# A change to a kernel

A Trainium2 kernel in Tile. Each change is traced through the code before it is run; then its result is given, and at the end why.

## The inputs

From the reference program:

~~~python
D_MODEL = 1024
BATCH = 1
SEQ = 1024
DEPTH = 1
DEC_BATCH = 1
DEC_SEQ = 512
PAST_LEN = 128
HEAD_DIM = 64
A_HEADS = D_MODEL // 128
A_KV_HEADS = 2
A_GROUP = A_HEADS // A_KV_HEADS
B_HEADS = D_MODEL // 128
D_FF = 4 * D_MODEL
GRID_W = 64
Q_BLOCK = 128
NA_WIN_ROWS = 8
NA_WIN_COLS = 16
ROPE_THETA = 10000.0
AXIS_ROPE_DIM = HEAD_DIM // 2
EPS = 1e-6
NEG_INF = -1e30
A_Q_W = A_HEADS * HEAD_DIM
A_KV_W = A_KV_HEADS * HEAD_DIM
B_W = B_HEADS * HEAD_DIM
W_IN_SPLITS = (A_Q_W, A_KV_W, A_KV_W, B_W, B_W, B_W, D_MODEL, D_MODEL)
W_IN_COLS = sum(W_IN_SPLITS)
kernel_name = "gated_gqa_axialrope_natten_encoder"
_drawn_inputs = setup_inputs
def setup_inputs(seed: int = 0) -> dict:
    key = jax.random.key(seed)
    ks = jax.random.split(key, 16)
    f32 = jnp.float32
    nrm = lambda k, shape, s: jax.random.normal(k, shape, f32) * s
    return {
        "x_prompt": nrm(ks[0], (BATCH, SEQ, D_MODEL), 1.0),
        "x_sample": nrm(ks[1], (DEC_BATCH, DEC_SEQ, D_MODEL), 1.0),
        "norm_mix_g": 1.0 + nrm(ks[2], (DEPTH, D_MODEL), 0.02),
        "w_in": nrm(ks[3], (DEPTH, D_MODEL, W_IN_COLS), D_MODEL ** -0.5),
        "a_q_norm_g": 1.0 + nrm(ks[4], (DEPTH, HEAD_DIM), 0.02),
        "a_k_norm_g": 1.0 + nrm(ks[5], (DEPTH, HEAD_DIM), 0.02),
        "b_rel_pos_bias": nrm(ks[6], (DEPTH, B_HEADS, 2 * NA_WIN_ROWS - 1, 2 * NA_WIN_COLS - 1), 0.1),
        "w_proj_a": nrm(ks[7], (DEPTH, A_Q_W, D_MODEL), A_Q_W ** -0.5),
        "w_proj_b": nrm(ks[8], (DEPTH, B_W, D_MODEL), B_W ** -0.5),
        "w_out": nrm(ks[9], (DEPTH, D_MODEL, D_MODEL), D_MODEL ** -0.5),
        "norm_mlp_g": 1.0 + nrm(ks[10], (DEPTH, D_MODEL), 0.02),
        "w_mlp_up": nrm(ks[11], (DEPTH, D_MODEL, D_FF), D_MODEL ** -0.5),
        "w_mlp_down": nrm(ks[12], (DEPTH, D_FF, D_MODEL), D_FF ** -0.5),
        "norm_final_g": 1.0 + nrm(ks[13], (D_MODEL,), 0.02),
    }
def setup_inputs(seed=0):
    import zlib
    import numpy as np
    out = dict(_drawn_inputs(seed))
    spreads = {}
    factors = {'norm_mix_g': 8.0,
     'a_q_norm_g': 8.0,
     'a_k_norm_g': 8.0,
     'b_rel_pos_bias': 6.806,
     'norm_mlp_g': 9.531,
     'norm_final_g': 7.466}
    for name, (base, spread) in spreads.items():
        noise = np.random.default_rng([zlib.crc32(name.encode()), seed]).standard_normal(out[name].shape)
        drawn = base * np.exp(spread * noise) if base else spread * noise
        out[name] = __import__('jax').numpy.asarray(drawn.astype(out[name].dtype))
    for name, factor in factors.items():
        out[name] = (out[name] * factor).astype(out[name].dtype)
    return out
~~~

## The kernel

This version passes the check below. Parts that the changes do not touch are left out, as marked.

~~~python
from contextlib import ExitStack
from functools import partial
import numpy as np
import concourse.bass as bass
import concourse.tile as tile
from concourse import mybir
from concourse.masks import make_identity
from concourse._compat import with_exitstack
F32 = mybir.dt.float32
F32R = mybir.dt.float32r
BF16 = mybir.dt.bfloat16
F16 = mybir.dt.float16
AF = mybir.ActivationFunctionType
ALU = mybir.AluOpType
AX = mybir.AxisListType
P = 128
D = 1024
NC8 = D // P
HD = 64
# ... lines 20 to 24 left out
VTOP = 60000.0
# ... lines 26 to 45 left out
class Fill:
    def __init__(self):
        self.work = []
    def add(self, gen):
# ... lines 50 to 61 left out
def encoder(ctx: ExitStack, tc: tile.TileContext, xs, outs, w):
    nc = tc.nc
    dram = ctx.enter_context(tc.tile_pool(name="dram", bufs=1, space=bass.MemoryType.DRAM))
    cst = ctx.enter_context(tc.tile_pool(name="cst", bufs=1))
    sml = ctx.enter_context(tc.tile_pool(name="sml", bufs=8))
    mix = ctx.enter_context(ExitStack())
    edge = ctx.enter_context(tc.tile_pool(name="edge", bufs=1, side="right"))
    edge_t = edge.tile([P, 24], F32, name="edge_t")
    nc.vector.memset(edge_t, 0.0)
    right = ctx.enter_context(ExitStack())
    s8r = right.enter_context(tc.tile_pool(name="s8r", bufs=NRIGHT, side="right"))
    rawp = mix.enter_context(tc.tile_pool(name="rawp", bufs=3))
    sgp = mix.enter_context(tc.tile_pool(name="sgp", bufs=2))
# ... lines 75 to 80 stand in the diff
        pbig.clear()
        pbig[n] = bigs.enter_context(tc.tile_pool(name=f"pbig{n}", bufs=4 // n, space=bass.MemoryType.PSUM))
    set_bigs(2)
    hd = dram.tile([NTOK, D], F32, name="hd")
    hnd = dram.tile([NTOK, D], F32, name="hnd")
    def phase(name, bufs=2):
        return tc.tile_pool(name=name, bufs=bufs, reuse_waits="tile")
    def slot(shape, dt, name, left=False):
        return (s8l if left else s8r).tile(shape, dt, tag="s8", name=name)
    def slot_left(shape, dt, name):
        return slot(shape, dt, name, True)
    def mm(name):
        return pmm.tile([P, 512], F32, tag="mm", name=name)
# ... lines 94 to 99 left out
    mhalf = cst.tile([P, 8], F32, name="mhalf")
    svs = cst.tile([P, 40], F32, name="svs")
    nc.vector.memset(mhalf, -0.5)
# ... lines 103 to 106 left out
    CW = 16.0 / VTOP**2
    ones = sc[:, 192 : 192 + P]
    def take_weight_scale(pt, q, by, inv):
        nc.vector.tensor_scalar(q, pt, 1e-36, None, op0=ALU.max)
        nc.gpsimd.tensor_tensor(by, q, mhalf[:, 0:1], op=ALU.pow)
        nc.gpsimd.tensor_scalar(inv, q, by, 1.0, op0=ALU.mult, op1=ALU.mult)
    def all_rows(pt, ones, cols, pin=False):
        for i, c in enumerate(cols):
            op = nc.tensor.matmul(pt, ones, c, start=(i == 0), stop=(i == len(cols) - 1))
            if pin:
                tc.keep_in_program_order(op)
    def up_raw(raw, fb, i):
        return nc.sync.dma_start(
            raw,
            w["w_mlp_up"][0][i * 512 : (i + 1) * 512, fb * FB : (fb + 1) * FB].rearrange("(k p) c -> p k c", p=P),
        )
    def first_scales():
        nc.gpsimd.memset(svs[:, 14:15], -1.0)
        for fb in range(3):
            for i in range(2):
                raw = rawp.tile([P, 1024], F32, tag="raw", name=f"rawt{fb}_{i}")
# ... lines 128 to 131 left out
        for fb in range(3):
            yield
            pt = mm(f"fs{fb}")[:, 0:1]
# ... lines 135 to 137 left out
    def row_bcast(dst, src, n, rep=1):
        return nc.sync.dma_start(dst, bass.AP(tensor=src.tensor, offset=src.offset, ap=[[0, P], [0, rep], [1, n]]))
    def setup_tables():
        gq = sgp.tile([P, 512], F32, tag="sg", name="gq", bufs=2)[:, 0:HD].rearrange("p (o d) -> p o d", o=1)
# ... lines 142 to 149 left out
        g8 = sgp.tile([P, 512], F32, tag="sg", name="g8", bufs=2)[0:NC8, 0:P]
        nc.scalar.dma_start(g8, bass.AP(tensor=src.tensor, offset=src.offset, ap=[[P, NC8], [1, P]]))
        ones = sgp.tile([P, 512], F32, tag="sg", name="ones", bufs=2)[0:1, 0:P]
        tc.keep_in_program_order(nc.vector.memset(ones, 1.0))
        return row, g8, ones
    def first_norm(xt, gb, row, g8, ones, pool, nm):
        warm_up(6)
        pt = big("grow")
# ... lines 158 to 165 left out
        tc.keep_in_program_order(nc.scalar.activation(xn, xt, AF.Square, accum_out=ss[:, 0:1]))
# ... lines 167 to 180 left out
    def warm_up(n):
        pt = big("warm")
        for i in range(n):
            nc.tensor.transpose(pt[:, i % 8 * P : (i % 8 + 1) * P], ident, ident)
    def value_scales(pool):
        gc = pool.tile([P, 8], F32, tag="gc", name="gc", bufs=1)
        src = w["norm_mix_g"]
# ... lines 188 to 193 left out
        def load(b):
            off, nh, kb = blocks[b]
            ncol = P if nh == 2 else 256
            raw = rawp.tile([P, 1024], F32, tag="raw", name=f"rawvs{b}")
# ... lines 198 to 205 left out
        for b, (off, nh, kb) in enumerate(blocks):
            rv = raws[b]
            dst = top[:, 0:2, :] if nh == 2 else top[:, 2 + b // 3, kb * 4 : kb * 4 + 4]
            nc.vector.tensor_reduce(
                dst.rearrange("p h k -> p k h") if nh == 2 else dst,
                rv.rearrange("p k (h d) -> p k h d", d=HD) if nh == 2 else rv,
                axis=AX.X,
# ... lines 213 to 222 left out
        nc.vector.tensor_reduce(svs[:, 8:12], top, axis=AX.X, op=ALU.add)
        yield
        pt = mm("vs")[:, 0:4]
        nc.tensor.matmul(pt, ones, svs[:, 8:12], start=True, stop=True)
        nc.vector.tensor_scalar(svs[:, 4:8], pt, 1e-30, None, op0=ALU.add)
        nc.vector.reciprocal(svs[:, 0:4], svs[:, 4:8])
        nc.vector.tensor_scalar(svs[:, 4:8], svs[:, 4:8], 1.0 / PSC, None, op0=ALU.mult)
    pads = []
    def load_pad():
        pad = sgp.tile([P, 512], F32, tag="sg", name="pad", bufs=2)[0:24, :].rearrange("p (h c) -> p h c", h=8)
# ... lines 233 to 241 left out
    def rstd(ss, n, width, name, pin=False):
        m = sml.tile([P, 8], F32, tag="ms", name=f"ms_{name}")
        op = nc.vector.tensor_scalar(m[:, :n], ss, 1.0 / width, EPS, op0=ALU.mult, op1=ALU.add)
        if pin:
            tc.keep_in_program_order(op)
        r = sml.tile([P, 8], F32, tag="rs", name=f"rs_{name}")
        nc.gpsimd.tensor_tensor(r[:, :n], m[:, :n], mhalf[:, :n], op=ALU.pow)
        return r
    def split(hi, lo, src, pin=False):
        op = nc.scalar.activation(hi, src, AF.Copy)
        if pin:
            tc.keep_in_program_order(op)
        n = src.shape[1]
        cut = [0, n // 2, n] if n % 2 == 0 else [0, n]
        for a, b in zip(cut, cut[1:]):
# ... lines 257 to 262 stand in the diff
            if pin:
                tc.keep_in_program_order(op)
    def warm_table(func, after, nm):
# ... lines 266 to 273 stand in the diff
        res = []
        v = src.rearrange("(k p) c -> p k c", p=P)
        hi = lo = None
        for k0 in range(0, nk, kp):
            kn = min(kp, nk - k0)
            raw = rawp.tile([P, 1024], F32, tag="raw", name=f"raw_{name}_{k0}")
            rv = raw.rearrange("p (k c) -> p k c", c=ncol)[:, :kn, :]
            op = nc.sync.dma_start(rv, v[:, k0 : k0 + kn, off : off + ncol])
            if pin:
# ... lines 283 to 297 stand in the diff
                hold.append(cut)
            for i in range(kn):
                res.append((hi[:, kk + i, :], lo[:, kk + i, :]))
        return res
    pending = []
    def flush(pin=False):
        while pending:
            op = pending.pop(0)()
            if pin:
                tc.keep_in_program_order(op)
    def norm_load(x, tt, pool, nm, bufs=2, pin=False):
        xt = pool.tile([P, D], F32, tag="xt", name=f"xt{nm}", bufs=bufs)
        op = nc.sync.dma_start(xt, x[tt * P : (tt + 1) * P, :])
        if pin:
            tc.keep_in_program_order(op)
        return xt
    def norm_tile(src, gb, pool, nm, tag="xn", bufs=2, pin=False, between=None):
        xn = pool.tile([P, D], F32, tag=tag, name=f"xn{nm}", bufs=bufs)
        ss = sml.tile([P, 8], F32, tag="ss", name=f"ss{nm}")
        op = nc.scalar.activation(xn, src, AF.Square, accum_out=ss[:, 0:1])
        if pin:
            tc.keep_in_program_order(op)
        r = rstd(ss[:, 0:1], 1, D, nm, pin)
        if between is not None:
            between()
        op = nc.vector.scalar_tensor_tensor(xn, src, r[:, 0:1], gb, op0=ALU.mult, op1=ALU.mult)
        if pin:
            tc.keep_in_program_order(op)
        return xn
    def norm_to(xn, src, gb, nm):
        ss = sml.tile([P, 8], F32, tag="ss", name=f"ss{nm}")
        nc.scalar.activation(xn, src, AF.Square, accum_out=ss[:, 0:1])
# ... lines 330 to 332 left out
    def transpose_tile(xn, dest, j, nm, pin=False, between=()):
        pt = big(f"pt{nm}")
        for c in range(NC8):
            nc.tensor.transpose(pt[:, c * P : (c + 1) * P], xn[:, c * P : (c + 1) * P], ident)
        view = [
            (
                pt[:, q * 512 : (q + 1) * 512].rearrange("p (c t) -> p c t", t=P),
# ... lines 340 to 344 left out
        for src, hi, lo in view:
# ... lines 346 to 348 left out
        for i, (src, hi, lo) in enumerate(view):
# ... lines 350 to 358 left out
    def open_bb():
        bbs.append(ctx.enter_context(tc.tile_pool(name="bb", bufs=7, side="right", reuse_waits="tile")))
# ... lines 361 to 368 left out
    def pair_t(nm, j, tiles, B, banks, tmp):
# ... lines 370 to 382 left out
        def lo(i, src, eng=nc.vector):
# ... lines 384 to 405 left out
    class Trunk:
# ... lines 407 to 418 left out
        def stat(self, tt, pool, xt, pin=False, xn=None):
# ... lines 420 to 427 left out
        def scale(self, st, gb):
# ... lines 429 to 438 left out
        def p0_first(self, xn, gcol, between):
            hi, lo = self.xhl[0] = new_hl(f"x{self.N}_0", (True, self.NB == 1))
# ... lines 441 to 460 left out
    def run(tr, nxt, first):
        N, x, T, NT, NB = tr.N, tr.x, tr.T, tr.NT, tr.NB
# ... lines 463 to 465 left out
        ND = 4 if NB == 2 else 0
        NP = NT - ND
# ... lines 468 to 472 left out
        def gate(goff, dst, c0=0, c1=NC8):
            nxt_w = load_cols(win, goff + c0 * P, P, f"g{N}_{goff}_{c0}")
            yield
            for c in range(c0, c1):
                wg = nxt_w
                held = []
                if c + 1 < c1:
                    nxt_w = load_cols(win, goff + (c + 1) * P, P, f"g{N}_{goff}_{c + 1}", hold=held)
                for tb in range(NB):
# ... lines 482 to 490 left out
                    sg = sgp.tile([P, 512], F32, tag="sg", name=f"sg{nm}", bufs=2)
# ... lines 492 to 494 left out
        def finish_o(o, n, dst, pool, nm, inv=None):
# ... lines 496 to 501 left out
                b = sgp.tile([P, 512], F32, tag="sg", name=f"ot_{nm}", bufs=2)[0:HD, :]
# ... lines 503 to 510 left out
                raw = rawp.tile([P, 1024], F32, tag="raw", name=f"rawq{N}_{g}_{kb}")
# ... lines 512 to 519 left out
            raw = rawp.tile([P, 1024], F32, tag="raw", name=f"rawkv{N}_{g}")
# ... lines 521 to 529 left out
        def load_v(g, alloc, pin=False, hold=None):
# ... lines 531 to 535 left out
        for g in range(2):
            with phase(f"phR{N}_{g}") as ph:
# ... lines 538 to 564 left out
                        raw = rawp.tile([P, 1024], F32, tag="raw", name=f"rawq{N}_{g}_{kb}")
# ... lines 566 to 575 left out
                    raw = rawp.tile([P, 1024], F32, tag="raw", name=f"rawkv{N}_{g}")
# ... lines 577 to 690 left out
                for tt in range(NT):
# ... lines 692 to 743 left out
                    def rotate(tt, nm, z, zq, r, rt, pin):
# ... lines 745 to 755 left out
                        if ND:
                            if tt >= NP:
                                hi, lo = vpl[:, tt - NP, 0, :], vpl[:, tt - NP, 1, :]
                            else:
                                hi, lo = vhl[:, tt, 0:HD], vhl[:, tt, HD:P]
                            sv = svs[:, g : g + 1]
# ... lines 762 to 820 left out
            with phase(f"phA{N}_{g}") as ph:
                units = [(h, qb) for h in range(4) for qb in range(NB)]
                PP, PT = {}, {}
                inv = svs[:, 4 + g : 5 + g] if ND else None
                def s_tile(u, j):
# ... lines 826 to 836 left out
                    p = ph.tile([P, T], F32, tag="P", name=f"p{nm}", bufs=2 if ND else 8)
# ... lines 838 to 848 left out
                    hl = ph.tile([P, 2, ND * P], F16, tag="H", name=f"hl{nm}", bufs=2)
# ... lines 850 to 861 left out
                def turn(u, kc):
                    h, qb = u
                    pt = mm(f"pT{N}_{g}_{h}_{qb}_{kc}")
                    k0 = kc * P
# ... lines 866 to 869 left out
                    lo = ph.tile([P, 512], F32R, tag="ptl", name=f"ptl{N}_{g}_{h}_{qb}_{kc}", bufs=nb)
# ... lines 871 to 890 left out
                for j in range(4):
                    s_tile(units[0], j)
                    fill.pull(3 if ND else 2)
                queue = []
                for ui, u in enumerate(units):
                    h, qb = u
                    if first:
# ... lines 898 to 900 left out
                        if g == 0 and ui == 2:
                            early["v"] = load_v(1, slot)
                    nxt_u = units[ui + 1] if ui + 1 < len(units) else None
                    sdone, tn, dn = 0, 0, NP
                    for i in range(NT):
                        if ND:
# ... lines 907 to 909 left out
                        if turns and not (ND and i == 0):
                            queue.append((u, i if not ND else tn, turn(u, i if not ND else tn)))
                            tn += 1
                        for _ in range(scores if nxt_u is not None else 0):
                            s_tile(nxt_u, sdone)
                            sdone += 1
                        fill.pull(1 if NB == 1 or i % 4 < 3 else 0)
                        if ND and i == 0:
                            queue.append((u, 0, turn(u, 0)))
                            tn = 1
                        if vals is None:
                            if len(queue) > 2:
                                pv(*queue.pop(0))
                            continue
# ... lines 924 to 927 left out
                            dn += 1
                fill.drain()
                for item in queue:
                    pv(*item)
# ... lines 932 to 949 stand in the diff
                    hold.append(cut)
# ... lines 951 to 965 stand in the diff
                    p_ = mm(f"ppa{N}_{c}_{tb}")
                    cs = slice(tb * 512, tb * 512 + 512)
                    za = pool.tile([P, 512], F32, tag="za", name=f"za{N}_{c}_{tb}", bufs=2)
                    nc.sync.dma_start(za, zg[0][c * P : (c + 1) * P, cs])
                    for k in range(4):
                        mm3(p_, wp[k][0], wp[k][1], oA[k][:, 0, cs], oA[k][:, 1, cs], k == 0, k == 3)
                        if k < 3:
                            yield
                    nc.vector.scalar_tensor_tensor(
# ... lines 975 to 980 stand in the diff
        nq = rows * 16
        set_bigs(1)
        with phase(f"phB{N}") as ph:
            JN = 3 - halves
# ... lines 985 to 987 left out
            def prep(h):
# ... lines 989 to 991 left out
                v = slot([P, 4, rows // 4, P], F32R if JN == 2 else F16, f"vs{N}_{h}")
# ... lines 993 to 1001 left out
            def load_qk(pr, hold=None):
                return (
                    load_cols(win, 768 + pr * P, P, f"bq{N}_{pr}", hold=hold),
                    load_cols(win, 1280 + pr * P, P, f"bk{N}_{pr}", hold=hold),
                )
            def qkproj(pr, wqk, dest):
                wq, wk = wqk
                qT = slot([P, 2, T], F32R, f"qB{N}_{pr}")
                kT = [slot([P, 2, T], F32R, f"kB{N}_{pr}_{e}") for e in range(2)]
                dest[pr] = (qT, kT)
                for tb in range(NB):
                    cs = slice(tb * 512, tb * 512 + 512)
                    pq = mm(f"pqb{N}_{pr}_{tb}")
# ... lines 1015 to 1055 left out
            def s_unit(u):
                h, js = u
                p = ph.tile([P, 2, nkey], F32, tag="pb", name=f"pb{N}_{h}_{js[0]}", bufs=2)
# ... lines 1059 to 1061 left out
                for x, (j, hf) in enumerate((j, hf) for j in js for hf in range(halves)):
# ... lines 1063 to 1086 left out
                    nc.vector.tensor_tensor_reduce(
                        out=sb, in0=so, in1=bm, op0=ALU.add, op1=ALU.min, scale=-1.0, scalar=3e38,
                        accum_out=nm_[:, x : x + 1],
# ... lines 1090 to 1118 left out
            def t_unit(u):
# ... lines 1120 to 1124 left out
                hl = ph.tile([P, 4, 2, 1, P], F32R, tag="bh", name=f"bh{nm}", bufs=2)
                pt = mm(f"ptb{nm}")
# ... lines 1127 to 1135 left out
            def v_unit(u):
                h, js = u
                nm = f"{N}_{h}_{js[0]}"
                hl = PT.pop(u)
                o = mm(f"ob{nm}")
                if halves == 2:
                    ov = o.rearrange("p (i h q) -> p i h q", i=2, h=2)
                    seq = [
                        (ov[:, :, a:b, :], kc, js[0], hl[:, kc, :, a:b, :], n == 0, n == 3)
                        for n, (kc, a, b) in enumerate([(1, 0, 2), (2, 0, 2), (0, 0, 1), (3, 1, 2)])
                    ]
                else:
                    ov = o.rearrange("p (x i q) -> p x i q", x=2, i=2)
                    seq = [
                        (ov[:, x], kc, j, hl[:, 2 * x + kc, :, 0, :], kc == 0, kc == 1)
# ... lines 1151 to 1153 left out
                for dst, kc, j, part, first_, last_ in seq:
                    nc.tensor.matmul(
                        dst, strips[h][:, j, kc, :], part, start=first_, stop=last_, skip_group_check=True
                    )
                ps = slice(64 * (h % 2), 64 * (h % 2) + 64) if h >= 6 else slice(0, 64)
                t = ph.tile([HD, 512], F32, tag="ot", name=f"ot_B{nm}", bufs=1)
                b = ph.tile([P, 512], F32, tag="os", name=f"os_B{nm}", bufs=2)[ps]
                if JN == 1:
                    nc.scalar.activation(t, o[HD:P], AF.Copy, scale=svs[HD:P, 6 + h // 4 : 7 + h // 4])
                    nc.vector.scalar_tensor_tensor(
                        b, o[0:HD], svs[0:HD, 6 + h // 4 : 7 + h // 4], t, op0=ALU.mult, op1=ALU.add
                    )
                else:
                    nc.scalar.activation(t, o[HD:P], AF.Copy)
                    nc.vector.tensor_tensor(b, o[0:HD], t, op=ALU.add)
                if halves == 2:
                    b0, b1 = b[:, 0:256], b[:, 256:512]
                    def place(t_):
                        return t_[:, js[0] * 256 : js[0] * 256 + 256]
                else:
                    bv = b.rearrange("p (x i q) -> p x i q", x=2, i=2)
                    b0, b1 = bv[:, :, 0, :], bv[:, :, 1, :]
                    def place(t_):
                        v = t_.rearrange("p (j q) -> p j q", q=P)
                        return v[:, 1:3] if js[0] == 1 else v[:, 0:4:3]
                nc.gpsimd.tensor_tensor(b0, b0, b1, op=ALU.add)
                if h < 6:
# ... lines 1181 to 1193 stand in the diff
            prep(0)
            fill.add(gate(3328, zg[1]))
            wqk = load_qk(0)
            fill.pull(1)
            for _ in qkproj(0, wqk, qk):
# ... lines 1199 to 1202 left out
            per = 2 * len(groups)
# ... lines 1204 to 1206 left out
            for i in range(n + LS + LV):
                if NB == 1:
# ... lines 1209 to 1213 left out
                if i < n:
# ... lines 1215 to 1218 left out
                    if i % per == (6 if JN == 1 else 2) and i + 2 < n:
                        while held:
                            held.pop(0)()
                        qp = qkproj(i // per + 1, wqk, qk)
                        for _ in range(NC8):
                            next(qp)
                    if i % per == per - 1 and qp is not None:
# ... lines 1226 to 1233 left out
                if i % per == 0 and i // per < 3:
                    wqk = load_qk(i // per + 1, held)
                if i == n - (6 if first else 9):
                    pa = proj_a(ph, held)
                    next(pa)
                if i == n - (4 if JN == 2 else 8):
                    fill.drain()
                    fill.add(pa)
                if qp is not None and NB == 2:
# ... lines 1243 to 1251 left out
        set_bigs(2)
        mgs = {}
        with phase(f"phG{N}") as ph:
            oX = load_o(1) + oX3
            wos = [None, None]
# ... lines 1257 to 1263 stand in the diff
                    r = rawp.tile([P, 1024], F32, tag="raw", name=f"hn0_{t}")
                    nc.sync.dma_start(r, hnd[t * P : (t + 1) * P, :])
                    res.append(r)
                    if between:
                        between.pop(0)()
                return res
            xr_of = {}
            def rows_late(tt):
                xr = ph.tile([P, D], F32, tag="k4", name=f"xr{N}_1_{tt}", bufs=4)[:, 0:512]
                op = nc.sync.dma_start(xr, x[tt * P : (tt + 1) * P, 512:1024])
                if tt == NT - 1:
                    tc.keep_in_program_order(op)
                xr_of[tt] = xr
            def pool_wp(shape, dt, name):
                return ph.tile(shape, dt, tag="k4", name=name, bufs=4)
            def pool_wo(shape, dt, name):
                parts.append(name)
                if len(parts) <= 6:
                    return slot(shape, dt, name, nxt is None and len(parts) > 4)
                return ph.tile(shape, dt, tag="wo", name=name, bufs=2)
            fsc = first_scales() if not first else iter(())
# ... lines 1285 to 1296 stand in the diff
                    nc.sync.dma_start(zs_of[tb], zg[1][c * P : (c + 1) * P, tb * 512 : tb * 512 + 512])
                    pp_of[tb] = mm(f"ppb{nm}")
                todo = [(tb, k) for tb in range(NB) for k in range(4)]
                if c == 0:
                    todo.sort(key=lambda e: e[1] == 3)
                for tb, k in todo:
                    mv = [oX[k][:, i, tb * 512 : tb * 512 + 512] for i in range(2)]
                    mm3(pp_of[tb], wp[k][0], wp[k][1], mv[0], mv[1], k == 0, k == 3)
                    if k < 3:
# ... lines 1306 to 1317 stand in the diff
            gb = gb[:, 0]
            if first:
                nc.vector.tensor_reduce(svs[:, 16:17], gb, axis=AX.X, op=ALU.max, apply_absolute_value=True)
                nc.vector.tensor_scalar(
                    svs[:, 17:18], svs[:, 16:17], 1e-30, 4.0 * D**0.5 / VTOP, op0=ALU.add, op1=ALU.mult
                )
                nc.vector.reciprocal(svs[:, 16:17], svs[:, 17:18])
            nc.scalar.activation(gb, gb, AF.Copy, scale=svs[:, 16:17])
            gn = None
            if nxt is not None:
# ... lines 1328 to 1331 left out
            for half in range(2):
                wo = wos[half]
                hc = slice(half * 512, half * 512 + 512)
                for tt in range(NT):
# ... lines 1336 to 1339 left out
                    later = half == 1 and nxt is None and tb == 1
                    if later:
                        if tt not in xr_of:
                            rows_late(tt)
                        xr = xr_of.pop(tt)
                    else:
                        xr = tmp_zs(f"xr{nm}")
                        nc.sync.dma_start(xr, x[tt * P : (tt + 1) * P, hc])
                    ht = hs_[tt // 2][:, tt % 2, :] if tb == 0 else None
                    if ht is None and half == 1 and not later:
                        ht = ph.tile([P, D], F32, tag="k4", name=f"ht{nm}", bufs=4)
                        nc.sync.dma_start(ht[:, 0:512], hd[rows_, 0:512])
                    if half == 1 and nxt is not None and tt == 0:
                        for t_ in (0, 1, 2, 3):
                            if t_ < 2:
                                xa[t_] = ph.tile([P, D], F32, tag="k4", name=f"xa{N}_{t_}", bufs=4)
                            else:
                                xa[t_] = rawp.tile([P, D], F32, tag="raw", name=f"xa{N}_{t_}")
                            nc.sync.dma_start(xa[t_], nxt.x[t_ * P : (t_ + 1) * P, :])
                        ahead.append((0, norm_tile(xa[0], gn, ph, f"n{N}_0", "k4", 4)))
                    if half == 0 and NB == 1:
                        if tt == 0:
                            both = [big(f"op{N}_{i}") for i in range(2)]
                            o4 = [b_[:, q * 512 : q * 512 + 512] for b_ in both for q in range(2)]
                        todo = [(k, i) for k in range(NC8) for i in range(4)] if tt == 0 else []
                        o = o4[tt]
                    else:
                        o = mm(f"op{nm}")
# ... lines 1368 to 1378 left out
                            k == NC8 - 1,
                        )
                    if half == 1 and nxt is not None and tt + 1 < NT:
                        ahead.append((tt + 1, norm_tile(xa[tt + 1], gn, ph, f"n{N}_{tt + 1}", "k4", 4, True)))
# ... lines 1383 to 1389 stand in the diff
                            (nc.scalar if half == 1 else nc.gpsimd).dma_start(hd[rows_, hc], ht[:, hc])
                        elif half == 1:
# ... lines 1392 to 1401 stand in the diff
                        if later:
                            late_norms.append(r0)
                        else:
                            hn = norm_tile(ht, gb, ph, f"h{nm}", "k4", 4)
                            nc.gpsimd.dma_start(hnd[rows_, :], hn)
                        if nxt is None:
                            if tt == 2:
                                hn_t = hn_raw(0)
                            if tt == 3:
                                right.close()
                                open_bb()
                                a11 = sgp.tile([P, 4, P], F32, tag="sg", name="a11", bufs=2)
# ... lines 1414 to 1416 left out
                            if 3 <= tt <= 5:
                                j = tt - 3
                                if j == 2:
                                    a0 = B0["rest", 0]
                                    nc.scalar.activation(a0[:, 0], a11, AF.Copy, scale=col(0))
                                    nc.vector.scalar_tensor_tensor(
                                        a0[:, 1], a11, col(0), a0[:, 0], op0=ALU.mult, op1=ALU.subtract
                                    )
                                    first_a0.append(a0)
                                both = [big(f"pt0_{j}_{i}") for i in range(2)]
                                banks = [b_[:, q * 512 : q * 512 + 512] for b_ in both for q in range(2)]
                                pair_t(f"0_{j}", j, hn_t, B0, banks, tmp_zs)
                                if j < 2:
                                    early = [lambda: [rows_late(t) for t in (5, 6)], lambda: rows_late(7)]
# ... lines 1431 to 1436 stand in the diff
        bb = bbs[0]
        kh = ms.enter_context(phase("kh", 16))
        k4 = ms.enter_context(phase("k4", 8))
        k2 = ms.enter_context(phase("k2", 14))
        ps = ms.enter_context(tc.tile_pool(name="ps", bufs=8, space=bass.MemoryType.PSUM, reuse_waits="tile"))
# ... lines 1442 to 1458 left out
        def bank(name):
            return ps.tile([P, 512], F32, tag="ps", name=name)
        def t2(name, shape=(P, 512), dt=F32):
            return k2.tile(list(shape), dt, tag="k2", name=name)
        def raw4(name):
            return rw.tile([P, D], F32, tag="rw", name=name)
        def cut(hi, lo, src):
            nc.scalar.activation(hi, src, AF.Copy)
            nc.vector.tensor_tensor(lo, src, hi.bitcast(F32), op=ALU.subtract)
        def cut16(hi, lo, src, by):
            nc.scalar.activation(hi, src, AF.Copy, scale=by)
            nc.vector.scalar_tensor_tensor(lo, src, by, hi, op0=ALU.mult, op1=ALU.subtract)
        def row_sums(raw, n, nm):
            junk = t2(f"sq{nm}", (P, 1024), BF16)
            nc.scalar.activation(junk, raw, AF.Square, accum_out=col(n))
        def chunk_scale(fb):
            raw = raw_up[0, fb]
            n = 48 + 2 * (fb % 8)
            def take():
                pt = bank(f"sc{fb}")[:, 0:1]
# ... lines 1479 to 1489 left out
        def down_load(n):
            g, i, r_ = n // 4 % NG, n % 4, n // 16
            raw = as_rows(spare[n % 5])
            W_S.dma_start(raw, wd_v[r_, g, :, i, :])
            to_sum.append(lambda: row_sums(raw, 128 + n, f"wd{n}"))
        def down_scale(src, by):
            def top():
                nc.vector.tensor_reduce(col(173), src, axis=AX.X, op=ALU.max)
            def take():
                pt = bank(f"sw{by}")[:, 0:1]
# ... lines 1500 to 1511 left out
        INV = {"d": 170, "r": 171}
# ... lines 1513 to 1544 left out
        gl, hl = [], {}
# ... lines 1546 to 1570 left out
        def up_steps(st, ops):
            nm = f"{st[0]}_{st[1]}"
            raw = raw_up.pop(st)
# ... lines 1574 to 1602 left out
        def up(st, A, B, side):
# ... lines 1604 to 1611 left out
            def prod(out, i, bi, more):
                for k in range(4):
                    mm3(
# ... lines 1615 to 1621 left out
                        pin=True,
# ... lines 1623 to 1863 left out
        def h_load(b, half):
            for q in (2 * b, 2 * b + 1):
                hc = slice(half * 512, half * 512 + 512)
# ... lines 1867 to 1871 left out
        def final(t):
# ... lines 1873 to 1875 left out
            dst = outs[0][t * P : (t + 1) * P, :] if t < 4 else outs[1][(t - 4) * P : (t - 3) * P, :]
# ... lines 1877 to 1900 left out
        def final_last(o, e, t, before):
# ... lines 1902 to 1913 left out
            by = col(INV["r"])
# ... lines 1915 to 1926 left out
        def final_scale(t, h, y, width):
            s_ = early[t]
            dst = outs[1][(t - 4) * P : (t - 3) * P, :]
# ... lines 1930 to 1942 left out
        def gain(o, b, half, j):
            t = b * NTB + j
            h = hs[t // 3][:, t % 3, half * 512 : half * 512 + 512]
            by = col(INV["r"])
# ... lines 1947 to 1956 left out
        for i, (p, g, j) in enumerate(order):
# ... lines 1958 to 1970 left out
            fresh = acc[j] is None
            if fresh:
                acc[j] = bank(f"dn{p}_{j}")
            if i + 1 == len(order):
                hi, lo = a_hl.pop((p, g, j))
                e = bank(f"dne{p}_{j}")[:, 0:256]
                for out, c0 in ((acc[j][:, 0:256], 0), (e, 256)):
                    for k in range(4):
                        t = b_hl[p, g][k]
                        mm3(
                            out, hi[:, k, :], lo[:, k, :], t[:, 0, c0 : c0 + 256], t[:, 1, c0 : c0 + 256],
# ... lines 1982 to 2004 left out
                if p == 7:
                    todo.append(lambda t=NTB + j: final_half(t))
                if p == 2:
                    scales = final_rest(NTB + j, 512 if j + 2 < NTB else 256)
# ... lines 2009 to 2014 stand in the diff
    t = np.arange(n)
    inv = np.float32(10000.0) ** (-np.arange(0, 32, 2, dtype=np.float32) / np.float32(32))
    ang = np.concatenate(
        [(t // GRID_W).astype(np.float32)[:, None] * inv, (t % GRID_W).astype(np.float32)[:, None] * inv], axis=-1
# ... lines 2019 to 2039 left out
_WEIGHTS = [
    "norm_mix_g", "w_in", "a_q_norm_g", "a_k_norm_g", "b_rel_pos_bias", "w_proj_a", "w_proj_b",
    "w_out", "norm_mlp_g", "w_mlp_up", "w_mlp_down", "norm_final_g",
]
_OUTS = [(1, 1024, 1024), (1, 512, 1024)]
def kernel(**inputs):
# ... lines 2046 to 2049 left out
    def given(name, a):
        a = np.ascontiguousarray(a)
        arrays[f"in_{name}_dram"] = a
        return nc.dram_tensor(f"in_{name}_dram", a.shape, mybir.dt.from_np(a.dtype), kind="ExternalInput").ap()
# ... lines 2054 to 2059 left out
    outs = [nc.dram_tensor(f"out_{i}_dram", s, F32, kind="ExternalOutput").ap() for i, s in enumerate(_OUTS)]
# ... lines 2061 to 2064 left out
~~~

## The check

Each version is built for the chip and then run in the instruction-level simulator with its race detector on. The run must end, and the outputs must be finite and agree with the reference within bounds. A version can fail by a data race, a semaphore race, a deadlock, NaN or inf, wrong values, a read of memory that it has not written, or a refusal by the build. The simulator fills memory that was never written with NaN and refuses most reads of bytes that still belong to an earlier tile. Tile gives a tile its slot at its first write; tiles of one tag take their slots in the order in which the code first writes them, while other ready work may be reordered; a deadlock over slots is found when the kernel is built.

## Change 1, to the kernel above

~~~diff
--- before.py
+++ after.py
@@ -75,6 +75,7 @@
     s8l = mix.enter_context(tc.tile_pool(name="s8l", bufs=NLEFT))
     pmm = mix.enter_context(tc.tile_pool(name="pmm", bufs=4, space=bass.MemoryType.PSUM))
     bigs = mix.enter_context(ExitStack())
+    jk = mix.enter_context(ExitStack())
     pbig = {}
     def set_bigs(n):
         bigs.close()
@@ -257,6 +258,47 @@
             op = nc.vector.tensor_tensor(lo[:, a:b], src[:, a:b], hi[:, a:b].bitcast(F32), op=ALU.subtract)
             if pin:
                 tc.keep_in_program_order(op)
+    def split16(hi, lo, src, by):
+        nc.scalar.activation(hi, src, AF.Copy, scale=by)
+        n = src.shape[1]
+        cut = [0, n // 2, n] if n % 2 == 0 else [0, n]
+        if len(src.shape) == 4:
+            parts = [(x[:, :, j] for x in (lo, src, hi)) for j in range(src.shape[2])]
+        else:
+            parts = [(x[:, a:b] for x in (lo, src, hi)) for a, b in zip(cut, cut[1:])]
+        for lo_, src_, hi_ in parts:
+            nc.vector.scalar_tensor_tensor(lo_, src_, by, hi_, op0=ALU.mult, op1=ALU.subtract)
+    def sv(n):
+        return svs[:, n : n + 1]
+    junk = []
+    def square_of(raw, n):
+        nc.scalar.activation(junk[0][:, 0 : raw.shape[1]], raw, AF.Square, accum_out=edge_t[:, n : n + 1])
+    SQ = {"w_proj_a": 0, "w_proj_b": 8, "w_out": 16}
+    WBY = {"w_proj_a": 20, "w_proj_b": 21, "w_out": 22}
+    def project_scales():
+        on = sgp.tile([P, 512], F32, tag="sg", name="won", bufs=2)[:, 0:P]
+        nc.gpsimd.memset(on, CW)
+        e3 = edge_t.rearrange("p (w n) -> p w n", n=8)
+        nc.vector.tensor_reduce(svs[:, 26:29], e3, axis=AX.X, op=ALU.add)
+        pt = mm("wsc")[:, 0:3]
+        nc.tensor.matmul(pt, on, svs[:, 26:29], start=True, stop=True)
+        nc.vector.tensor_scalar(svs[:, 26:29], pt, 1e-16, None, op0=ALU.max)
+        nc.gpsimd.tensor_tensor(svs[:, 20:23], svs[:, 26:29], mhalf[:, 0:3], op=ALU.pow)
+        nc.gpsimd.tensor_tensor(svs[:, 26:29], svs[:, 26:29], svs[:, 20:23], op=ALU.mult)
+        def scaled(dst, a, by):
+            nc.gpsimd.tensor_scalar(dst, a, by, 1.0, op0=ALU.mult, op1=ALU.mult)
+        for br in range(2):
+            nc.vector.tensor_tensor(sv(23 + br), sv(2 * br), sv(2 * br + 1), op=ALU.min)
+            nc.vector.reciprocal(sv(30 + br), sv(23 + br))
+            scaled(sv(30 + br), sv(30 + br), sv(26 + br))
+        nc.vector.reciprocal(sv(32), sv(31))
+        nc.vector.tensor_tensor(sv(33), sv(30), sv(31), op=ALU.add)
+        nc.vector.tensor_scalar(sv(34), sv(33), VTOP * 512**0.5 / 4.0, None, op0=ALU.mult)
+        nc.vector.reciprocal(sv(35), sv(34))
+        scaled(sv(36), sv(30), sv(32))
+        scaled(sv(37), sv(31), sv(35))
+        nc.gpsimd.tensor_scalar(sv(37), sv(37), 0.5, 1.0, op0=ALU.mult, op1=ALU.mult)
+        scaled(sv(38), sv(34), sv(28))
     def mm3(out, ah, al, bh, bl, start, stop, pin=False, **kw):
         for n, (a, b) in enumerate(((ah, bh), (ah, bl), (al, bh))):
             op = nc.tensor.matmul(out, a, b, start=start and n == 0, stop=stop and n == 2, **kw)
@@ -266,8 +308,10 @@
         d = sml.tile([P, 4], F32, tag="wt", name=f"wt{nm}", bufs=2)[:, 0:1]
         nc.scalar.activation(d, after, func)
     win = w["w_in"][0]
-    def load_cols(src, off, ncol, name, alloc=None, pin=False, hold=None):
+    def load_cols(src, off, ncol, name, alloc=None, pin=False, hold=None, of=None):
         alloc = alloc or slot
+        pair = of is not None and of[0]
+        WT = F16 if pair else F32R
         kp = 1024 // ncol
         per = 2048 // ncol
         nk = src.shape[0] // P
@@ -283,15 +327,22 @@
                 tc.keep_in_program_order(op)
             if nk * ncol * 2 <= 2048:
                 if hi is None:
-                    both = alloc([P, 2, nk, ncol], F32R, f"w_{name}")
+                    both = alloc([P, 2, nk, ncol], WT, f"w_{name}")
                     hi, lo = both[:, 0], both[:, 1]
                 kk = k0
             else:
                 if k0 % per == 0:
-                    hi = alloc([P, min(per, nk), ncol], F32R, f"wh_{name}_{k0}")
-                    lo = alloc([P, min(per, nk), ncol], F32R, f"wl_{name}_{k0}")
+                    hi = alloc([P, min(per, nk), ncol], WT, f"wh_{name}_{k0}")
+                    lo = alloc([P, min(per, nk), ncol], WT, f"wl_{name}_{k0}")
                 kk = k0 % per
-            cut = partial(split, hi[:, kk : kk + kn, :], lo[:, kk : kk + kn, :], rv, pin)
+            args = (hi[:, kk : kk + kn, :], lo[:, kk : kk + kn, :], rv)
+            if pair:
+                cut = partial(split16, *args, sv(WBY[of[1]]))
+            else:
+                cut = partial(split, *args, pin)
+                if of is not None:
+                    n = SQ[of[1]] + of[2] + k0 // kp
+                    square_of(rv.rearrange("p k c -> p (k c)"), n)
             if hold is None:
                 cut()
             else:
@@ -932,18 +983,20 @@
         aside.close()
         mA = {}
         wp_b = []
+        OT = F16 if ND else F32R
         oX3 = []
         def load_o(br, hold=None):
             parts = []
             for k in range(4 - br):
                 raw = rawp.tile([P, 1024], F32, tag="raw", name=f"rawo{N}_{br}_{k}")
                 nc.sync.dma_start(raw[:, :T], (oad, obd)[br][k * P : (k + 1) * P, :])
-                t = slot([P, 2, T], F32R, f"oX{N}_{br}_{k}", first and br + k == 0)
+                t = slot([P, 2, T], OT, f"oX{N}_{br}_{k}", first and br + k == 0)
                 if br == 0:
-                    cut = partial(split, t[:, 0, :], t[:, 1, :], raw[:, :T])
+                    args = (t[:, 0, :], t[:, 1, :], raw[:, :T])
                 else:
                     hl = [t[:, i, :].rearrange("p (r j c) -> p r j c", j=4, c=16) for i in range(2)]
-                    cut = partial(split, hl[0], hl[1], raw[:, :T].rearrange("p (j r c) -> p r j c", j=4, c=16))
+                    args = (hl[0], hl[1], raw[:, :T].rearrange("p (j r c) -> p r j c", j=4, c=16))
+                cut = partial(split16, *args, sv(23 + br)) if ND else partial(split, *args)
                 if hold is None or k < 3:
                     cut()
                 else:
@@ -951,15 +1004,15 @@
                 parts.append(t)
             return parts
         def proj_a(pool, hold):
-            nxt_w = load_cols(w["w_proj_a"][0], 0, P, f"pa{N}_0", slot_left)
+            nxt_w = load_cols(w["w_proj_a"][0], 0, P, f"pa{N}_0", slot_left, of=(ND, "w_proj_a", 0))
             oA = load_o(0, hold)
             yield
             for c in range(NC8):
                 wp = nxt_w
                 if c + 1 < NC8:
-                    nxt_w = load_cols(w["w_proj_a"][0], (c + 1) * P, P, f"pa{N}_{c + 1}", slot_left)
+                    nxt_w = load_cols(w["w_proj_a"][0], (c + 1) * P, P, f"pa{N}_{c + 1}", slot_left, of=(ND, "w_proj_a", c + 1))
                 else:
-                    wp_b.append(load_cols(w["w_proj_b"][0], 0, P, f"pb{N}_0"))
+                    wp_b.append(load_cols(w["w_proj_b"][0], 0, P, f"pb{N}_0", of=(ND, "w_proj_b", 0)))
                 for tb in range(NB):
                     if c % 4 == 0:
                         mA[tb, c // 4] = slot([P, 4, 512], F32, f"mA{N}_{tb}_{c}", True)
@@ -975,6 +1028,8 @@
                         mA[tb, c // 4][:, c % 4, :], za, 1.0, p_, op0=ALU.add, op1=ALU.mult
                     )
                     yield
+        if first:
+            junk.append(jk.enter_context(tc.tile_pool(name="junk", bufs=1)).tile([P, 1024], BF16, name="junk"))
         kr_n = 12 if halves == 2 else 8
         nkc = kr_n // 4
         nkey = kr_n * 32
@@ -1181,13 +1236,18 @@
                     late.append(lambda: nc.scalar.dma_start(place(obd[h * HD : h * HD + HD, :]), b0))
                     return
                 if not oX3:
-                    oX3.append(slot([P, 2, T], F32R, f"oX{N}_1_3"))
+                    oX3.append(slot([P, 2, T], OT, f"oX{N}_1_3"))
                 def token(t_):
                     v = t_.rearrange("p (r j c) -> p j r c", j=4, c=16)
                     return v[:, js[0]] if halves == 2 else v[:, 1:3] if js[0] == 1 else v[:, 0:4:3]
                 hi, lo = (token(oX3[0][ps, i, :]) for i in range(2))
                 b0 = b0.rearrange("p (r c) -> p r c" if halves == 2 else "p x (r c) -> p x r c", c=16)
                 def cut():
+                    if ND:
+                        by = svs[ps, 24:25]
+                        nc.scalar.activation(hi, b0, AF.Copy, scale=by)
+                        nc.vector.scalar_tensor_tensor(lo, b0, by, hi, op0=ALU.mult, op1=ALU.subtract)
+                        return
                     nc.scalar.activation(hi, b0, AF.Copy)
                     nc.vector.tensor_tensor(lo, b0, hi.bitcast(F32), op=ALU.subtract)
                 late.append(cut)
@@ -1257,7 +1317,7 @@
             parts = []
             bc = {}
             def tmp_zs(name):
-                return ph.tile([P, 512], F32, tag="zs", name=name, bufs=6 if nxt is not None else 8)
+                return ph.tile([P, 512], F32, tag="zs", name=name, bufs=5 if nxt is not None else 8)
             def hn_raw(j, between=None):
                 res = []
                 for t in (j, j + 3):
@@ -1285,12 +1345,12 @@
             for c in range(NC8):
                 wp = wp_b.pop(0)
                 for c_ in {0: (1, 2), NC8 - 2: (), NC8 - 1: ()}.get(c, (c + 2,)):
-                    wp_b.append(load_cols(w["w_proj_b"][0], c_ * P, P, f"pb{N}_{c_}", pool_wp))
+                    wp_b.append(load_cols(w["w_proj_b"][0], c_ * P, P, f"pb{N}_{c_}", pool_wp, of=(ND, "w_proj_b", c_)))
                 zs_of, pp_of = {}, {}
                 for tb in range(NB):
                     if c % 4 == 0:
                         mgs[tb, c // 4] = [
-                            slot([P, 4, 512], F32R, f"mg{N}_{tb}_{c}_{i}", NB == 1 or tb == 1) for i in range(2)
+                            slot([P, 4, 512], OT, f"mg{N}_{tb}_{c}_{i}", NB == 1 or tb == 1) for i in range(2)
                         ]
                     nm = f"{N}_{c}_{tb}"
                     zs_of[tb] = tmp_zs(f"zs{nm}")
@@ -1306,12 +1366,18 @@
                         continue
                     sg, p_ = zs_of[tb], pp_of[tb]
                     nc.vector.scalar_tensor_tensor(sg, sg, 1.0, p_, op0=ALU.add, op1=ALU.mult)
-                    nc.vector.tensor_tensor(sg, sg, mA[tb, c // 4][:, c % 4, :], op=ALU.add)
+                    ma = mA[tb, c // 4][:, c % 4, :]
                     hi, lo = (mgs[tb, c // 4][i][:, c % 4, :] for i in range(2))
+                    if ND:
+                        nc.vector.scalar_tensor_tensor(sg, ma, sv(36), sg, op0=ALU.mult, op1=ALU.add)
+                        nc.scalar.activation(hi, sg, AF.Copy, scale=sv(37))
+                        nc.vector.scalar_tensor_tensor(lo, sg, sv(37), hi, op0=ALU.mult, op1=ALU.subtract)
+                        continue
+                    nc.vector.tensor_tensor(sg, sg, ma, op=ALU.add)
                     nc.scalar.activation(hi, sg, AF.Copy, scale=0.5)
                     nc.vector.scalar_tensor_tensor(lo, sg, 0.5, hi.bitcast(F32), op0=ALU.mult, op1=ALU.subtract)
                 if c == 5:
-                    wos[0] = load_cols(w["w_out"][0], 0, 512, f"o{N}_0", pool_wo)
+                    wos[0] = load_cols(w["w_out"][0], 0, 512, f"o{N}_0", pool_wo, of=(ND, "w_out", 0))
             hs_ = {i: slot([P, 2, D], F32, f"h{N}_{i}") for i in range(2)}
             gb = ph.tile([P, 1, D], F32, tag="gb", name=f"gbm{N}", bufs=1)
             row_bcast(gb, w["norm_mlp_g"], D)
@@ -1383,7 +1449,10 @@
                     for _ in range((0, 2, 1, 1)[tt] if half == 1 and nxt is not None else 0):
                         nxt.p0_t(*ahead.pop(0))
                     if ht is not None:
-                        op = nc.vector.tensor_tensor(ht[:, hc], o, xr, op=ALU.add)
+                        if ND:
+                            op = nc.vector.scalar_tensor_tensor(ht[:, hc], o, sv(38), xr, op0=ALU.mult, op1=ALU.add)
+                        else:
+                            op = nc.vector.tensor_tensor(ht[:, hc], o, xr, op=ALU.add)
                         if half == 1 and nxt is not None:
                             tc.keep_in_program_order(op)
                         if nxt is None:
@@ -1392,10 +1461,10 @@
                             st = slice(0, D) if tb == 0 else hc
                             nc.gpsimd.dma_start(hd[rows_, st], ht[:, st])
                     else:
-                        nc.vector.tensor_tensor(xr, o, xr, op=ALU.add)
+                        nc.vector.scalar_tensor_tensor(xr, o, sv(38), xr, op0=ALU.mult, op1=ALU.add)
                         (nc.gpsimd if later else nc.scalar).dma_start(hd[rows_, hc], xr)
                     if half == 0 and tt == 0:
-                        wos[1] = load_cols(w["w_out"][0], 512, 512, f"o{N}_1", pool_wo)
+                        wos[1] = load_cols(w["w_out"][0], 512, 512, f"o{N}_1", pool_wo, of=(ND, "w_out", 4))
                     elif half == 0 or tt < 3:
                         next(fsc, None)
                     if half == 1:
@@ -1431,6 +1500,8 @@
                                     hn_t = hn_raw(j + 1, early if j else None)
             while ahead:
                 nxt.p0_t(*ahead.pop(0))
+            if first:
+                project_scales()
     def mlp():
         ms = ctx.enter_context(ExitStack())
         rw = ms.enter_context(phase("rw", 6))
@@ -2009,6 +2080,8 @@
     trunks = [Trunk(0, xs[0], 0), Trunk(1, xs[1], 512)]
     for i, tr in enumerate(trunks):
         run(tr, trunks[i + 1] if i + 1 < len(trunks) else None, i == 0)
+        if i == 0:
+            jk.close()
     mix.close()
     mlp()
 def _rope_table(n):
~~~

### Trace

1. The diff, hunk by hunk.
 - New `jk` stack inside `mix`.
 - New `split16`, `sv`, `square_of` and `project_scales`, touching `edge_t` columns 0..23, svs columns 20..38, tag `sg` and PSUM tag `mm`.
 - `load_cols` gains `of`. With `of[0]` true it allocates F16 tiles and cuts with `split16`. Otherwise it sums squares after the cut.
 - `load_o` and `oX3` use `OT`, and `load_o` uses `split16`.
 - `proj_a` passes `of`, and pool `junk` (2 KiB) opens in the first run.
 - The held cut in `v_unit` gets an ND branch.
 - Tag `zs` goes from 6 to 5 buffers when `nxt` exists.
 - `mg` becomes `OT`, the merge arithmetic gets an ND branch, and the `w_out` loads pass `of`.
 - The residual add uses `sv(38)`.
 - `project_scales()` runs at the end of the first run, and `jk.close()` follows it.

2. Which run is ND? `Trunk(0, xs[0], 0)` and `Trunk(1, xs[1], 512)` place trunk 0 at tokens 0..511, so it has NB = 1 and ND = 0. Trunk 1 has 1024 tokens, NB = 2 and ND = 4. Sums are gathered in run 0, and the scales made from them are consumed in run 1.

3. Do the `edge_t` columns cover everything?
 - `w_proj_a`: 512 rows, so nk = 4, ncol = 128, kp = 8. There is one trip per load with k0 = 0, giving columns 0..7 for c = 0..7.
 - `w_proj_b`: c_ = 0 from `proj_a`, then 1 and 2 at c = 0, 3 at c = 1, up to 7 at c = 5, giving columns 8..15.
 - `w_out`: ncol = 512, kp = 2, nk = 8, so k0 // kp is 0..3. With offsets 0 and 4 that gives columns 16..23.
 - The rearranged raw is 512 wide for the projections and 1024 for `w_out`, and `junk` has 1024 columns. `edge_t` is memset first. All 24 columns have a writer before `project_scales`.

4. Are the scale operands legal and written?
 - `e3` is [P, 3, 8], reduced on X into svs 26:29. The matmul's `[P, 3]` output goes to PSUM and is read by VectorE only. GpSimd touches svs and `mhalf`, both in SBUF, which respects the Trainium skill's "PSUM — Partial Sum Buffer" rule that GpSimd has no PSUM access.
 - Columns: 20:23 and 26:29 are written, then 23, 24, 30, 31, then 32..38. Each read follows its write. `sv(38)` fits in 40 columns.
 - Columns 0..3 come from `value_scales`. Its call site is left out, so nothing is claimed there.

5. Does the pool order hold? `junk` opens before phB and phG, and both are `with` blocks that end before `jk.close()`. In phG the 2 KiB of `junk` equals the one 2 KiB `zs` buffer removed. The total for phB cannot be formed.

6. Can a `zs` request in run 0 starve? NB = 1 takes one `zs` per c plus one `xr` per tt, each consumed in turn in the printed lines. Five buffers exceed that use.

7. `split16`, line by line. The high part is one ScalarE instruction over all of `hi`. The low parts come from
`parts = [(x[:, a:b] for x in (lo, src, hi)) for a, b in zip(cut, cut[1:])]`
and are consumed by `for lo_, src_, hi_ in parts`. Does each element keep its own a and b? The inner parentheses form a generator expression. Python evaluates its outermost iterable `(lo, src, hi)` at once, but `x[:, a:b]` only when the generator is unpacked. The list comprehension has finished by then, and a and b are shared variables of that comprehension holding their final values.

8. The pairs are (0, 2) and (2, 4), and after the comprehension a = 2, b = 4. Trip 1 unpacks generator 0 and gets `lo[:, 2:4]`. Trip 2 unpacks generator 1 and gets `lo[:, 2:4]` again. `lo[:, 0:2]` has no writer.

9. By hand for `load_o(0)` in run 1: src is [P, 1024], cut = [0, 512, 1024]. Both trips write `lo[:, 512:1024]`, and columns 0..511 of the low half stay unwritten. For `load_o(1)` the shape has 4 dims, and `(x[:, :, j] for x in ...)` reads j late in the same way. All four trips use j = 3, and j = 0, 1, 2 of lo are unwritten. For `w_out`, kn = 2 gives cut [0, 1, 2], so both trips write k index 1 and index 0 of each pair is never written.

10. Does anything else fill these bytes? `both` is a fresh tile from `slot_left` written only by the cut. `split16` writes hi at `both[:, 0]`, a different half. The old `split` loops over a and b directly with no generator, so run 0 is unaffected. Elsewhere `hi, lo = (mgs[...] ... for i in range(2))` unpacks immediately, which is sound.

11. Who reads them? In run 1, `proj_a` for c = 0, k = 0 calls `mm3(p_, wp[0][0], wp[0][1], oA[0][:, 0, cs], oA[0][:, 1, cs], ...)`. `wp[0][1]` is `lo[:, 0, :]` and, at tb = 0, `oA[0][:, 1, 0:512]` is the unwritten low half. The three products include (ah, bl) and (al, bh), so both are read. The slots are reused s8 memory whose bytes belong to earlier tiles, or were never written.

12. The remaining places. The ND cut in `v_unit` uses `svs[ps, 24:25]` on the same partitions as `b0`, and svs holds broadcast sums, so it is consistent. The merge writes full hi and lo for `mg`. The residual branch without `ht` occurs only at tb = 1, hence only in run 1, after `sv(38)` exists.

13. Weighing. The late-bound indices hold on every schedule and depend on no unseen line. The first consequence is TensorE reading low-part bytes that their tile never wrote, in the projection of branch A in the second trunk. Such a read should be refused, or meet the NaN fill, before any output can be compared. A read of unwritten or stale tile bytes is forecast as the first failure.

Verdict before the run: it reads memory that it has not written, or goes out of bounds (chance of passing: 3 in 100).

### Result

The version read memory that it had not written, or went out of bounds.

~~~text
RuntimeError: Attempt to read data for sbuf tensor oXs1_0_0_11002 (id: 1890) accessed memory that's potentially conflicting with
  - xs1_0h1_4343 (line 90, id: 738)
~~~

## Trying a fix

Steps 7, 9 and 11 found this fault. The message names `oXs1_0_0`, the tile of `load_o(0)` with k = 0 in the second trunk, still partly holding bytes of `xs1_0h1`, the earlier tile. Both generators in `split16` need their indices bound when `parts` is built.

~~~diff
--- before.py
+++ after.py
@@ -264,7 +264,7 @@
         cut = [0, n // 2, n] if n % 2 == 0 else [0, n]
         if len(src.shape) == 4:
-            parts = [(x[:, :, j] for x in (lo, src, hi)) for j in range(src.shape[2])]
+            parts = [[x[:, :, j] for x in (lo, src, hi)] for j in range(src.shape[2])]
         else:
-            parts = [(x[:, a:b] for x in (lo, src, hi)) for a, b in zip(cut, cut[1:])]
+            parts = [[x[:, a:b] for x in (lo, src, hi)] for a, b in zip(cut, cut[1:])]
         for lo_, src_, hi_ in parts:
             nc.vector.scalar_tensor_tensor(lo_, src_, by, hi_, op0=ALU.mult, op1=ALU.subtract)
~~~

Inner lists slice at once, so the cuts 0:512 and 512:1024, the weight cuts, and j = 0 to 3 each get their own writer. Instruction counts and tile sizes stay the same, and the build already ended within its space. The remaining risk is a fault that the refused read hid: the range of the F16 scales, or the chain from `sv(23)` to `sv(38)`, whose inputs partly come from left-out lines. The algebra of the printed lines cancels, so a pass is likely. Chance of passing: 88 in 100.

The patched version passed the check.

The run confirms that binding the indices at once removes the refused read, and no second fault shows within the check's bounds. It does not test the two brackets apart, so neither is proven alone; the patched version was not run on a chip. The patch cures the fault, adds no ordering and keeps all of the change. Looping directly over a and b, or over j, as `split` does with a and b, would serve as well.

## Why change 1 failed

The rule that decides the case is Python's evaluation order, applied to the code: an element of a generator expression is computed when the generator is unpacked, with the values that the comprehension's variables hold by then. Before the change, `split` sliced inside its own `for a, b` loop, so every range had a writer. By the code, a chip would be harmed: stale bytes would enter the accumulated product (not run).

The trace in hindsight. The trace's verdict was right. Steps 7 to 9 and step 11 decided it, and they hold. The message also settles step 11's open alternative, "or were never written": for the oX tile the bytes belonged to an earlier tile. It names the tile but not the columns, so the low half rests on the code.

Step 1 is false in "it sums squares after the cut": on the unscaled path with `of` given, `square_of(...)` is called before `if hold is None: cut()`. That has no bearing on the fault.

Step 4 left the call site of `value_scales` open; that part is left out. Step 5 could not total phB. The patched version keeps both pieces of code unchanged, and it passed.

To carry over. When a change builds a list of generator expressions that slice tiles by comprehension variables and unpacks them later, evaluate the indices at unpacking time and check that every range of the destination still has a writer.
